# A change to a kernel

A Trainium2 kernel in Tile. Each change is traced through the code before it is run; then its result is given, and at the end why.

## The inputs

From the reference program:

~~~python
D_MODEL = 1024
BATCH = 1
SEQ = 512
DEPTH = 1
CHUNK = 64
HEAD_DIM = 64
N_HEADS_A = 8
N_HEADS_B = 8
WIDTH_A = N_HEADS_A * HEAD_DIM
WIDTH_B = N_HEADS_B * HEAD_DIM
LEFT_CHUNKS = 8
BAND = (LEFT_CHUNKS + 1) * CHUNK
MAX_REL = 128
N_REL = 2 * MAX_REL + 1
SB_BLOCK = 128
N_EXPERTS = 16
N_GROUPS = 4
EXPERTS_PER_GROUP = N_EXPERTS // N_GROUPS
TOP_K = 2
D_EXPERT = 512
ALPHA = (2 * DEPTH) ** 0.25
BETA_INIT = (8 * DEPTH) ** -0.25
LN_EPS = 1e-5
SPLIT_A = 3 * WIDTH_A
SPLIT_B = SPLIT_A + 3 * WIDTH_B
PROJ_COLS = SPLIT_B + 2 * D_MODEL
kernel_name = "hybrid_chunked_relpos_stickbreaking_grouped_moe_deepnorm"
_drawn_inputs = setup_inputs
def setup_inputs(seed: int = 0) -> dict:
    key = jax.random.key(seed)
    ks = jax.random.split(key, 16)
    f32 = jnp.float32
    col_scale = np.ones((PROJ_COLS,), np.float32)
    col_scale[2 * WIDTH_A:3 * WIDTH_A] = BETA_INIT
    col_scale[SPLIT_A + 2 * WIDTH_B:SPLIT_B] = BETA_INIT
    x = jax.random.normal(ks[0], (BATCH, SEQ, D_MODEL), f32)
    w_in = jax.random.normal(ks[1], (DEPTH, D_MODEL, PROJ_COLS), f32) * D_MODEL ** -0.5 * jnp.asarray(col_scale)
    rel_bias = jax.random.normal(ks[2], (DEPTH, N_HEADS_A, N_REL), f32) * 0.1
    w_up_a = jax.random.normal(ks[3], (DEPTH, WIDTH_A, D_MODEL), f32) * WIDTH_A ** -0.5 * BETA_INIT
    w_up_b = jax.random.normal(ks[4], (DEPTH, WIDTH_B, D_MODEL), f32) * WIDTH_B ** -0.5 * BETA_INIT
    w_out = jax.random.normal(ks[5], (DEPTH, D_MODEL, D_MODEL), f32) * D_MODEL ** -0.5 * BETA_INIT
    ln1_g = 1.0 + 0.02 * jax.random.normal(ks[6], (DEPTH, D_MODEL), f32)
    ln1_b = 0.02 * jax.random.normal(ks[7], (DEPTH, D_MODEL), f32)
    w_router = jax.random.normal(ks[8], (D_MODEL, N_EXPERTS), f32) * D_MODEL ** -0.5
    b_router = 0.01 * jax.random.normal(ks[9], (N_EXPERTS,), f32)
    w_gate = jax.random.normal(ks[10], (DEPTH, N_EXPERTS, D_MODEL, D_EXPERT), f32) * D_MODEL ** -0.5 * BETA_INIT
    w_up = jax.random.normal(ks[11], (DEPTH, N_EXPERTS, D_MODEL, D_EXPERT), f32) * D_MODEL ** -0.5 * BETA_INIT
    w_down = jax.random.normal(ks[12], (DEPTH, N_EXPERTS, D_EXPERT, D_MODEL), f32) * D_EXPERT ** -0.5 * BETA_INIT
    ln2_g = 1.0 + 0.02 * jax.random.normal(ks[13], (DEPTH, D_MODEL), f32)
    ln2_b = 0.02 * jax.random.normal(ks[14], (DEPTH, D_MODEL), f32)
    return {"x": x, "w_in": w_in, "rel_bias": rel_bias, "w_up_a": w_up_a, "w_up_b": w_up_b,
            "w_out": w_out, "ln1_g": ln1_g, "ln1_b": ln1_b, "w_router": w_router,
            "b_router": b_router, "w_gate": w_gate, "w_up": w_up, "w_down": w_down,
            "ln2_g": ln2_g, "ln2_b": ln2_b}
def setup_inputs(seed=0):
    import zlib
    import numpy as np
    out = dict(_drawn_inputs(seed))
    spreads = {}
    factors = {'rel_bias': 8.0, 'w_up_a': 4.006, 'b_router': 16.346, 'ln2_g': 7.529, 'ln2_b': 7.885}
    for name, (base, spread) in spreads.items():
        noise = np.random.default_rng([zlib.crc32(name.encode()), seed]).standard_normal(out[name].shape)
        drawn = base * np.exp(spread * noise) if base else spread * noise
        out[name] = __import__('jax').numpy.asarray(drawn.astype(out[name].dtype))
    for name, factor in factors.items():
        out[name] = (out[name] * factor).astype(out[name].dtype)
    return out
~~~

## The kernel

This version passes the check below. Parts that the changes do not touch are left out, as marked.

~~~python
from contextlib import ExitStack
import concourse.bass as bass
import concourse.tile as tile
from concourse import mybir
from concourse._compat import with_exitstack
F32 = mybir.dt.float32
F32R = mybir.dt.float32r
BF = mybir.dt.bfloat16
I32 = mybir.dt.int32
AF = mybir.ActivationFunctionType
OP = mybir.AluOpType
AX = mybir.AxisListType
P = 128
S = 512
D = 1024
KT = D // P
NT = S // P
HD = 64
NE = 16
DE = 512
CAP = 128
ALPHA = 2.0 ** 0.25
EPS = 1e-5
SCALE = HD ** -0.5
NEG = -1.0e30
BIG = 16384
TINY = 2.0 ** -126
NG = 8
NRAW = 22
NRAW3 = 11
AHEAD = 4
RAW1 = 2
EARLY = 2
RING = 4
NXG = 2
LASTP = 180
WARM = 8
WARM2 = 18
NWO1 = 2
@with_exitstack
def kernel_body(ctx: ExitStack, tc: tile.TileContext, xT, x, wq, wv, relr, wupa, wupb, wout,
                      ln1g, ln1b, wrt, brt, gbc, wg, wu, wd, ln2g, ln2b, out):
    nc = tc.nc
    PSUM = bass.MemoryType.PSUM
    def sb(name, bufs=1, side="left"):
        return tc.tile_pool(name=name, bufs=bufs, side=side, reuse_waits="tile")
    def ps(name):
        return tc.tile_pool(name=name, bufs=1, space=PSUM, reuse_waits="tile")
    const = ctx.enter_context(sb("const"))
    ring = ctx.enter_context(sb("ring"))
    dram = ctx.enter_context(tc.tile_pool(name="dram", bufs=1, space=bass.MemoryType.DRAM))
    ctx.enter_context(nc.allow_non_contiguous_dma(reason="row layouts"))
    x1d = dram.tile([S, D], F32, name="x1d")
    accd = dram.tile([S, D], F32, name="accd")
    jp = const.tile([P, P], I32, name="jp")
    nc.gpsimd.iota(jp, pattern=[[1, P]], base=0, channel_multiplier=-1)
    ident = const.tile([P, P], F32, name="ident")
    nc.vector.tensor_scalar(ident, jp, 0.0, None, op0=OP.is_equal)
    identb = const.tile([P, P], BF, name="identb")
    nc.vector.tensor_scalar(identb, jp, 0.0, None, op0=OP.is_equal)
    sbmask = const.tile([P, P], BF, name="sbmask")
    nc.vector.tensor_scalar(sbmask, jp, 0.0, NEG, op0=OP.is_ge, op1=OP.mult)
    tri = const.tile([P, P], BF, name="tri")
    nc.vector.tensor_scalar(tri, jp, 0.0, None, op0=OP.is_gt)
    mhalf = const.tile([P, 1], F32, name="mhalf")
    nc.gpsimd.memset(mhalf, -0.5)
    ones = const.tile([P, P], BF, name="ones")
    nc.gpsimd.memset(ones, 1.0)
    onesf = const.tile([P, P], F32, name="onesf")
    nc.gpsimd.memset(onesf, 1.0)
    slots = const.tile([P, P], F32, name="slots")
    nc.gpsimd.iota(slots, pattern=[[1, P]], base=1, channel_multiplier=0,
                   allow_small_or_imprecise_dtypes=True)
    off4 = const.tile([P, NT], F32, name="off4")
    nc.gpsimd.iota(off4, pattern=[[-P, NT]], base=1, channel_multiplier=0,
                   allow_small_or_imprecise_dtypes=True)
    c4 = const.tile([P, 4], F32, name="c4")
    nc.gpsimd.iota(c4, pattern=[[-1, 4]], base=4, channel_multiplier=0, allow_small_or_imprecise_dtypes=True)
    tie = const.tile([P, 4, 4], F32, name="tie")
    nc.gpsimd.iota(tie, pattern=[[-1, 4], [1, 4]], base=0, channel_multiplier=0, allow_small_or_imprecise_dtypes=True)
    nc.vector.tensor_scalar(tie, tie, 0.0, -TINY, op0=OP.is_lt, op1=OP.mult)
    tokf = const.tile([P, NT, NE], F32, name="tokf")
    nc.gpsimd.iota(tokf, pattern=[[P, NT], [0, NE]], base=BIG, channel_multiplier=1,
                   allow_small_or_imprecise_dtypes=True)
    part = const.tile([P, 1], BF, name="part")
    nc.gpsimd.iota(part, pattern=[[0, 1]], base=0, channel_multiplier=1, allow_small_or_imprecise_dtypes=True)
    aux = const.tile([P, NT], BF, name="aux")
    nc.gpsimd.iota(aux, pattern=[[P, NT]], base=-BIG, channel_multiplier=0,
                   allow_small_or_imprecise_dtypes=True)
    wide = const.tile([P, 512], BF, name="wide")
    nc.vector.memset(wide, 1.0)
    ordered, pe_order = [False], [False]
    def ko(ins):
        pe = pe_order[0] and ins.ins.engine == mybir.EngineType.PE
        return tc.keep_in_program_order(ins) if ordered[0] or pe else ins
    def split_hi(raw, eng="a"):
        hi = ring.tile([P, 1024], F32R, name="whi", bufs=RING)
        lo = ring.tile([P, 1024], F32R, name="wlo", bufs=RING)
        if eng == "a":
            ko(nc.scalar.activation(hi, raw, AF.Copy))
        else:
            ko(nc.vector.tensor_copy(hi, raw))
        return raw, hi, lo
    def split_lo(raw, hi, lo, eng="v"):
        e = nc.vector if eng == "v" else nc.gpsimd
        ko(e.tensor_tensor(lo, raw, hi.bitcast(F32), op=OP.subtract))
        return hi, lo
    def split(raw, eng="a", leng="v"):
        return split_lo(*split_hi(raw, eng), leng)
    def split_w(src):
        raw = raw1.tile([P, 1024], F32, name="raw", bufs=RAW1)
        nc.sync.dma_start(raw, src)
        return split(raw)
    def busy(o, n):
        for _ in range(n):
            ko(nc.tensor.matmul(o, wide[:, :P], wide, start=True, stop=True))
    def mm3(o, ahi, alo, bhi, blo, start, stop):
        ko(nc.tensor.matmul(o, ahi, bhi, start=start, stop=False))
        ko(nc.tensor.matmul(o, ahi, blo, start=False, stop=False))
        ko(nc.tensor.matmul(o, alo, bhi, start=False, stop=stop))
    e_r1 = ExitStack()
    raw1 = e_r1.enter_context(sb("raw1", side="right"))
    e_o = ExitStack()
    opool = e_o.enter_context(sb("o", side="right"))
    e_x = ExitStack()
    xpool = e_x.enter_context(sb("xt", side="right"))
    e_g = ExitStack()
    gpool = e_g.enter_context(sb("gates", side="right"))
    e_at = ExitStack()
    at = e_at.enter_context(sb("at", side="right"))
    aps = e_at.enter_context(ps("aps"))
    xhi = xpool.tile([P, KT, S], F32R, name="xhi")
    xlo = xpool.tile([P, KT, S], F32R, name="xlo")
    VT = []
    OH = [opool.tile([P, 4, S], F32R, name=f"ohi{b}") for b in range(2)]
    OL = [opool.tile([P, 4, S], F32R, name=f"olo{b}") for b in range(2)]
    def load_x(c, first):
        raw = at.tile([P, 1024], F32, name="xr", bufs=2)
        if c == 0:
            w = raw1.tile([P, 1024], F32, name="raw", bufs=RAW1)
            hi = ring.tile([P, 1024], F32R, name="whi", bufs=RING)
            lo = ring.tile([P, 1024], F32R, name="wlo", bufs=RING)
# ... lines 143 to 159 left out
    def values(b):
        VT.append(at.tile([P, NT, 512], F32, name=f"v{b}"))
        acc = [aps.tile([P, 512], F32, name="s" if i < 2 else "tp", bufs=2) for i in range(NT)]
# ... lines 163 to 173 left out
    def project(col, done, psum=None):
        st = {}
        def step(kt):
            if kt == 0:
                st["w"] = split_w(wq[col])
                st["o"] = psum() if psum else aps.tile([P, S], F32, name="pj", bufs=3)
            hi, lo = st["w"]
            cs = slice(kt * P, (kt + 1) * P)
            mm3(st["o"], hi[:, cs], lo[:, cs], xhi[:, kt], xlo[:, kt], kt == 0, kt == KT - 1)
            if kt == KT - 1:
                done(st["o"])
        return [lambda kt=kt: step(kt) for kt in range(KT)]
    def qk_proj(b, pr):
        heads = [[], []]
        sgn = -SCALE if b == 0 else SCALE
        def q_done(pq):
            for h in range(2):
                hs = slice(h * HD, (h + 1) * HD)
                q = at.tile([P, S], F32R, name="q", bufs=4)
                nc.scalar.activation(q[0:HD], pq[hs], AF.Copy, scale=sgn)
                nc.vector.scalar_tensor_tensor(q[HD:P], pq[hs], sgn, q[0:HD].bitcast(F32),
                                               op0=OP.mult, op1=OP.subtract)
                heads[h].append(q)
        def k_done(pk):
            for h in range(2):
                hs = slice(h * HD, (h + 1) * HD)
                k1 = at.tile([P, S], F32R, name="k1", bufs=4)
                k2 = at.tile([P, S], F32R, name="k2", bufs=4)
                for z in range(2):
                    nc.scalar.activation(k1[z * HD:(z + 1) * HD], pk[hs], AF.Copy)
                for z in range(2):
                    nc.vector.tensor_tensor(k2[z * HD:(z + 1) * HD], pk[hs], k1[0:HD].bitcast(F32),
                                            op=OP.subtract)
                heads[h] += [k1, k2]
        return project(12 * b + pr, q_done), project(12 * b + 4 + pr, k_done), heads
    def scores(hd, i, mask):
        q, k1, k2 = hd
        n = (i + 1) * P
        nn = max(n, 256)
        s = aps.tile([P, S], F32, name="s", bufs=2)
        qs = q[:, i * P:(i + 1) * P]
        ko(nc.tensor.matmul(s[:, :nn], qs, k1[:, :nn], start=True, stop=False))
        ko(nc.tensor.matmul(s[:, :nn], qs, k2[:, :nn], start=False, stop=not mask))
        if mask:
            ko(nc.tensor.matmul(s[:, n - P:n], identb, sbmask, start=False, stop=True))
        return s
    class Head:
        def __init__(self, b, pr, h, hd):
            self.b, self.h, self.head, self.hd = b, h, 2 * pr + h, hd
            self.p, self.off = [], 0
        def S(self, i):
            (self.softmax if self.b == 0 else self.sticks)(i)
        def softmax(self, i):
            if i == 0:
                self.tb = at.tile([P, S], F32, name="bt", bufs=2)
# ... lines 229 to 231 left out
                self.st = at.tile([P, 3, NT], F32, name="st", bufs=2)
# ... lines 233 to 235 left out
            l = at.tile([P, S], F32, name="l", bufs=2)
            nc.vector.tensor_tensor_reduce(l[:, :n], s[:, :n], self.tb[:, S - n:], scale=1.0, scalar=-NEG,
                                           op0=OP.add, op1=OP.min, accum_out=st[:, 0, i:i + 1])
            p = at.tile([P, S], F32, name="p", bufs=6)
# ... lines 240 to 244 left out
        def sticks(self, i):
            n = (i + 1) * P
            s = scores(self.hd, i, True)
            kp = at.tile([P, S], F32, name="l", bufs=2)
            nc.scalar.activation(kp[:, :n], s[:, :n], AF.Sigmoid, scale=-1.0)
            bt = at.tile([P, S], F32, name="bt", bufs=2)
            nc.scalar.activation(bt[:, :n], s[:, :n], AF.Sigmoid)
            g = at.tile([P, S], F32, name="g", bufs=2)
            nc.vector.tensor_tensor_scan(g[:, :n][:, ::-1], kp[:, :n][:, ::-1], kp[:, :n][:, ::-1],
                                         1.0, op0=OP.mult, op1=OP.bypass)
            p = at.tile([P, S], F32, name="p", bufs=6)
# ... lines 256 to 258 left out
        def T(self, u):
            if u == 0:
                self.pT = at.tile([P, 1280], F32, name="pT", bufs=2)
            tp = aps.tile([P, S], F32, name="tp", bufs=2)
# ... lines 263 to 272 left out
        def V(self, pv):
            hs = slice(self.h * HD, (self.h + 1) * HD)
            cs = slice(self.head * HD, (self.head + 1) * HD)
            off = 0
            for j in range(NT):
                n = S - j * P
                ko(nc.tensor.matmul(pv[hs, j * P:], VT[self.b][:, j, cs], self.pT[:, off:off + n],
                                    start=j == 0, stop=j == NT - 1))
                off += n
    logits = []
    def gate(c, b, g, psum=None):
        def done(pg):
            if phase[0]:
                nc.scalar.activation(g, pg, AF.Sigmoid)
            else:
                nc.scalar.activation(g, pg, AF.Copy)
                logits.append(g)
        return project(24 + 8 * b + c, done, psum)
    early, queue, phase = {}, [], [0]
    for n in range(NG):
        c, b = divmod(n, 2)
        early[c, b] = gpool.tile([P, S], F32, name=f"ge{n}")
        queue += gate(c, b, early[c, b])
    def run(steps, n=KT):
        for f in steps[:n]:
            f()
        del steps[:n]
    pe_order[0] = True
    pairs = [(b, pr) for b in range(2) for pr in range(4)]
    busy(aps.tile([P, S], F32, name="pv", bufs=1), WARM)
# ... lines 303 to 308 left out
    def products(k):
        b, pr = pairs[k // 2]
        if k % 2 == 0:
            pvs.append(aps.tile([P, S], F32, name="pv", bufs=1))
        heads_[k].V(pvs[-1])
        if k % 2:
            nc.scalar.activation(OH[b][:, pr], pvs[-1], AF.Copy)
            nc.vector.tensor_tensor(OL[b][:, pr], pvs[-1], OH[b][:, pr].bitcast(F32), op=OP.subtract)
    pvs = []
    for k in range(2 * len(pairs)):
# ... lines 319 to 323 left out
        H = Head(b, pr, k % 2, heads[k % 2])
        if k % 2 == 0:
            nxt = None
            if k // 2 + 1 < len(pairs):
                Q, K, nxt = qk_proj(*pairs[k // 2 + 1])
                F = [Q, K]
            else:
                F = [queue, queue]
# ... lines 332 to 367 left out
    e_m = ExitStack()
    keep = ctx.enter_context(sb("keep"))
    raw3 = ctx.enter_context(sb("raw3"))
    x1p = e_m.enter_context(sb("x1"))
    mp = e_m.enter_context(sb("m"))
    mps = e_m.enter_context(ps("mps"))
    xn = [x1p.tile([P, D], F32, name=f"xn{i}") for i in range(NT)]
    lnw = x1p.tile([P, 2, D], F32, name="lnw")
    nc.scalar.dma_start(lnw[:, 0], ln1g.to_broadcast([P, D]))
    nc.scalar.dma_start(lnw[:, 1], ln1b.to_broadcast([P, D]))
    wr = mp.tile([P, KT, NE], F32, name="wr")
    nc.scalar.dma_start(wr, wrt.rearrange("(k p) e -> p k e", p=P))
    gb = mp.tile([P, 2, KT], F32, name="gb")
    nc.scalar.dma_start(gb, gbc)
    br = mp.tile([1, NE], F32, name="br")
    nc.scalar.dma_start(br, brt)
    wrb = mp.tile([P, KT, NE], F32, name="wrb")
# ... lines 385 to 388 left out
    MH, ML = ([raw3.tile([P, KT, P], F32R, name=f"raw{NRAW + 2 * i + n}") for i in range(NT)] for n in range(2))
    rsum = mp.tile([P, 2, NE], F32, name="rsum")
# ... lines 391 to 393 left out
    pgb = mps.tile([P, 2, NE], F32, name="tx")
    nc.tensor.matmul(pgb, onesf, rsum, start=True, stop=True)
    gbw = mp.tile([P, 2, NE], F32, name="gbw")
    nc.vector.tensor_copy(gbw, pgb)
    wo = []
    for c2 in range(KT // 2):
        gates = {}
        for c in (2 * c2, 2 * c2 + 1):
            for b in range(2):
                if (c, b) in early:
                    g = early[c, b]
                else:
                    g = mp.tile([P, S], F32, name=f"g{b}", bufs=2)
                    run(gate(c, b, g, lambda: mps.tile([P, S], F32, name="a", bufs=3)))
                gates[c, b] = g
        for b, wup in enumerate((wupa, wupb)):
            hi, lo = split_w(wup[c2])
            for c in (2 * c2, 2 * c2 + 1):
                g = gates[c, b]
                pu = mps.tile([P, S], F32, name="a", bufs=3)
                for kt in range(4):
                    cs = slice(kt * 256 + (c % 2) * P, kt * 256 + (c % 2) * P + P)
                    mm3(pu, hi[:, cs], lo[:, cs], OH[b][:, kt], OL[b][:, kt], kt == 0, kt == 3)
                nc.vector.tensor_tensor(g, g, pu, op=OP.mult)
        if c2 == 3:
            wo = [split_w(wout[0, c]) for c in range(NWO1)]
        for c in (2 * c2, 2 * c2 + 1):
            m = gates[c, 0]
            nc.vector.tensor_tensor(m, m, gates[c, 1], op=OP.add)
            for i in range(NT):
                ts = slice(i * P, (i + 1) * P)
                nc.scalar.activation(MH[i][:, c], m[:, ts], AF.Copy)
                nc.vector.tensor_tensor(ML[i][:, c], m[:, ts], MH[i][:, c].bitcast(F32), op=OP.subtract)
    e_g.close()
    e_x.close()
    e_o.close()
    e_r1.close()
    rawp = ctx.enter_context(sb("raw2", side="right"))
    mp2 = e_m.enter_context(sb("m2"))
    loaded, nbig = [], [0]
    nwo = 8 - NWO1
    rota = [*range(nwo, NRAW), *range(nwo), *range(NRAW, NRAW + NRAW3)]
    def slot(n):
        return n if n < nwo else rota[(n - nwo) % len(rota)]
    def place(n, dt=F32):
        return (rawp if n < NRAW else raw3 if n < NRAW + 8 else raw4).tile([P, 1024], dt, name=f"raw{n}")
    def big(dt=F32):
        n = slot(nbig[0])
        nbig[0] += 1
        return place(n, dt)
    def load2(src):
        raw = big()
        nc.sync.dma_start(raw, src)
        return raw
# ... lines 448 to 450 left out
    for e in range(NE + 1):
# ... lines 452 to 456 left out
        stream += gu[AHEAD:]
    def prefetch(hold=False):
        n = len(loaded)
        if n < len(stream):
            raw = big()
            if hold:
                ko(nc.gpsimd.memset(raw[0:1, 0:1], 0.0))
            o = raw if len(stream[n].shape) == 2 else raw.rearrange("p (k f) -> p k f", k=2)
            ko(nc.sync.dma_start(o, stream[n]))
            loaded.append(raw)
    used = []
    def next_w(hi=False):
        n = len(used)
        k = n % 12
        if hi:
            used.append(n)
            return split_hi(loaded[n])
        pool = n < LASTP and k in (1, 4, 7, 10)
        r = split(loaded[n], "v" if k == 7 and n > 8 else "a", "g" if pool else "v")
        used.append(n)
        if n >= 4:
            prefetch()
        return r
    po = [mps.tile([P, 512], F32, name="o", bufs=4) for _ in range(NT)]
    for c in range(4):
        hi, lo = wo[c]
# ... lines 483 to 488 left out
    stt = [mp.tile([P, 4 if i == NT - 1 else 2, 6], F32, name=f"lnst{i}") for i in range(NT)]
    def residual(i, hs, po):
        ko(nc.vector.scalar_tensor_tensor(xn[i][:, hs], xn[i][:, hs], ALPHA, po, op0=OP.mult, op1=OP.add))
        w = 256 if i == NT - 1 else 512
        for k in range(hs.start // w, hs.stop // w):
            ko(nc.vector.bn_stats(stt[i][:, k], xn[i][:, k * w:(k + 1) * w]))
    h0, h1 = slice(0, 512), slice(512, D)
    q2, q3 = slice(512, 768), slice(768, D)
# ... lines 497 to 499 left out
    for _ in range(NRAW):
        prefetch()
    def small(name, dt=F32):
        return mp.tile([P, NT, NE], dt, name=name)
    lofs = small("lofs")
    lg = keep.tile([P, NT, NE], F32, name="lg")
    mb = keep.tile([P, NT, NE], BF, name="mb")
    pos = keep.tile([P, NT, NE], F32, name="pos")
    vmax = keep.tile([P, NT], F32, name="vmax")
    rs = keep.tile([P, NT], F32, name="rs")
    idx = keep.tile([P, NE], I32, name="idx")
    lp = mps.tile([P, 2, NT, NE], F32, name="tx")
    mvs = []
    def bc(t, n):
        return t[:, :, None].to_broadcast([P, NT, n])
    xts = {}
    def router_t(i, hf, a=0, b=4):
        tp = mps.tile([P, 512], F32, name="a", bufs=3)
        for k in range(a, b):
            kt = 4 * hf + k
            ko(nc.tensor.transpose(tp[:, k * P:(k + 1) * P], xn[i][:, kt * P:(kt + 1) * P], ident))
        if a == 0:
            xts[i, hf] = mp.tile([P, 512], F32, name=f"g{hf}", bufs=2)
        cs = slice(a * P, b * P)
        ko(nc.scalar.activation(xts[i, hf][:, cs], tp[:, cs], AF.Copy))
    def router_m(i, hf, a=0, b=4):
        for k in range(a, b):
            ko(nc.tensor.matmul(lp[:, hf, i], xts[i, hf][:, k * P:(k + 1) * P], wr[:, 4 * hf + k],
                                start=k == 0, stop=k == 3))
    def norm_stats(i):
        mv = mp.tile([P, 4], F32, name="lnmv", bufs=4)
        mvs.append(mv)
        ko(nc.vector.bn_aggr(mv[:, 0:2], stt[i].rearrange("p a b -> p (a b)")))
        ko(nc.vector.tensor_scalar(mv[:, 1:2], mv[:, 1:2], EPS, None, op0=OP.add))
        ko(nc.gpsimd.tensor_tensor(rs[:, i:i + 1], mv[:, 1:2], mhalf, op=OP.pow))
    def offset_mean(i):
        ko(nc.vector.scalar_tensor_tensor(lofs[:, i], gbw[:, 0], mvs[i][:, 0:1], lp[:, 0, i],
                                          op0=OP.mult, op1=OP.subtract))
    def offsets(i):
        mv = mvs[i]
        ko(nc.vector.tensor_tensor(mv[:, 2:3], mv[:, 1:2], rs[:, i:i + 1], op=OP.mult))
        ko(nc.vector.scalar_tensor_tensor(lofs[:, i], gbw[:, 1], mv[:, 2:3], lofs[:, i],
                                          op0=OP.mult, op1=OP.subtract))
    x1s = []
    def norm(i):
        mv = mvs[i]
        ko(nc.vector.scalar_tensor_tensor(mv[:, 3:4], mv[:, 0:1], -1.0, rs[:, i:i + 1], op0=OP.mult, op1=OP.mult))
        ko(nc.scalar.activation(xn[i], xn[i], AF.Identity, bias=mv[:, 3:4], scale=rs[:, i:i + 1]))
        for k, op in enumerate((OP.mult, OP.add)):
            for hs in (h0, h1):
                ko(nc.gpsimd.tensor_tensor(xn[i][:, hs], xn[i][:, hs], lnw[:, k, hs], op=op))
    def store(d, i, hs=slice(0, D)):
        ko(nc.sync.dma_start(d[i * P:(i + 1) * P, hs], x1s[i][:, hs]))
    pp = mps.tile([P, NT, NE], F32, name="o", bufs=4)
    def route(i):
        v = lg[:, i].rearrange("p (g e) -> p g e", g=4)
        ko(nc.vector.tensor_tensor_reduce(lg[:, i], lp[:, 1, i], lofs[:, i], scale=1.0, scalar=NEG,
                                          op0=OP.add, op1=OP.max, accum_out=vmax[:, i:i + 1]))
        gm, en, og, d, c, rk = (mp.tile([P] + sh, F32, name=n, bufs=2) for n, sh in (
            ("gm", [4]), ("en", [4]), ("og", [4]), ("d", [4, 4, 4]), ("c", [4, 4, 4]), ("rk", [4, 4])))
        kk = mp.tile([P, 1], F32, name="kk", bufs=2)
        ko(nc.vector.tensor_reduce(gm, v, axis=AX.X, op=OP.max))
        ko(nc.vector.tensor_tensor(d, v[:, :, None, :].to_broadcast([P, 4, 4, 4]),
                                   v[:, :, :, None].to_broadcast([P, 4, 4, 4]), op=OP.subtract))
        ko(nc.vector.scalar_tensor_tensor(en, gm, vmax[:, i:i + 1], c4, op0=OP.is_equal, op1=OP.mult))
        ko(nc.vector.tensor_tensor(c, d, tie[:, None].to_broadcast([P, 4, 4, 4]), op=OP.is_gt))
        ko(nc.vector.tensor_reduce(kk, en, axis=AX.X, op=OP.max))
        ko(nc.vector.tensor_reduce(rk, c, axis=AX.X, op=OP.add))
        ko(nc.vector.tensor_scalar(og, en, kk, None, op0=OP.is_equal))
        ko(nc.vector.scalar_tensor_tensor(mb[:, i].rearrange("p (g e) -> p g e", g=4), rk, 2.0,
                                          og[:, :, None].to_broadcast([P, 4, 4]), op0=OP.is_lt, op1=OP.mult))
    def positions(i):
        ko(nc.tensor.matmul(pp[:, i], tri, mb[:, i], start=True, stop=i == 0))
        for j in range(i):
            ko(nc.tensor.matmul(pp[:, i], ones, mb[:, j], start=False, stop=j == i - 1))
        ko(nc.vector.scalar_tensor_tensor(pos[:, i], pp[:, i], 1.0, mb[:, i], op0=OP.add, op1=OP.mult))
    def slot_onehot(e, oh=None, a=0, b=NT):
        if oh is None:
            oh = keep.tile([P, NT, P], BF, name="oh", bufs=2)
        ko(nc.vector.tensor_tensor(oh[:, a:b], slots[:, None, :].to_broadcast([P, b - a, P]),
                                   pos[:, a:b, e:e + 1].to_broadcast([P, b - a, P]), op=OP.is_equal))
        return oh
    def slot_rows(e, oh, pi):
        for i in range(NT):
            ko(nc.tensor.matmul(pi, oh[:, i], part, start=i == 0, stop=False))
            ko(nc.tensor.matmul(pi, oh[:, i], aux[:, i:i + 1], start=False, stop=i == NT - 1))
    def slot_weights(e, oh, pw):
        for i in range(NT):
            ko(nc.tensor.matmul(pw, oh[:, i], wp[:, i, e], start=i == 0, stop=i == NT - 1))
    def slot_tables(a, b, ohs, psum, tag):
        pi = psum.tile([P, b - a, 4], F32, **tag)
        for e in range(a, b):
            oh = ohs[e] if ohs else lateoh
            if not ohs:
                slot_rows(e, oh, pi[:, e - a, 0:1])
            slot_weights(e, oh, pi[:, e - a, 1:4])
        if not ohs:
            ko(nc.vector.tensor_scalar(idx[:, a:b], pi[:, :, 0], float(BIG), None, op0=OP.add))
        ko(nc.vector.tensor_reduce(wsl[:, a:b], pi[:, :, 1:4], axis=AX.X, op=OP.add))
    lateoh = None
    p2 = {}
    def out_proj(i, a, b, cols=slice(0, 512)):
        if a == 0 and cols.start == 0:
            p2[i] = mps.tile([P, 512], F32, name="o", bufs=4)
        for kt in range(a, b):
            hi, lo = wo[kt // 2]
            ws = slice((kt % 2) * 512 + cols.start, (kt % 2) * 512 + cols.stop)
            mm3(p2[i][:, cols], MH[i][:, kt], ML[i][:, kt], hi[:, ws], lo[:, ws], kt == 0, kt == KT - 1)
        if b == KT:
            residual(i, slice(512 + cols.start, 512 + cols.stop), p2[i][:, cols])
    ordered[0] = True
    for i in range(NT - 1):
# ... lines 612 to 624 left out
        else:
            router_m(i - 1, 1)
            offset_mean(i - 1)
            offsets(i - 1)
            route(i - 1)
        out_proj(i, 3, 5)
        if i == 0:
            router_m(1, 0)
            router_t(2, 0)
        elif i == 1:
            router_t(3, 0)
        out_proj(i, 5, 7)
        if i < 2:
            router_m(2 + i, 0)
        out_proj(i, 7, KT)
        norm_stats(i)
        if i:
            positions(i - 1)
        for n in range(EARLY):
            prefetch()
    ohs = [slot_onehot(e, None, 0, 2) for e in range(2)]
    x1s.append(mp2.tile([P, D], F32, name="x1o"))
    ca, cb = slice(0, 256), slice(256, 512)
    out_proj(3, 0, 4, ca)
    router_t(2, 1)
    norm(2)
    store(x1d, 2)
    store(accd, 2)
    out_proj(3, 4, 6, ca)
    router_m(2, 1)
    offset_mean(2)
    offsets(2)
    route(2)
    out_proj(3, 6, KT, ca)
    out_proj(3, 0, 4, cb)
    router_t(3, 1, 0, 2)
    out_proj(3, 4, 6, cb)
    positions(2)
    for e in range(2):
        slot_onehot(e, ohs[e], 2, 3)
    out_proj(3, 6, KT, cb)
    router_m(3, 1, 0, 2)
    norm_stats(3)
    router_t(3, 1, 2, 4)
    offset_mean(3)
    x3 = x1s[3]
    for hs in (h0, h1):
        ko(nc.vector.scalar_tensor_tensor(x3[:, hs], xn[3][:, hs], mvs[3][:, 0:1], lnw[:, 0, hs],
                                          op0=OP.subtract, op1=OP.mult))
    router_m(3, 1, 2, 4)
    ko(nc.vector.scalar_tensor_tensor(x3[:, q3], x3[:, q3], rs[:, 3:4], lnw[:, 1, q3], op0=OP.mult, op1=OP.add))
    for hs in (h0, q2):
        ko(nc.scalar.activation(x3[:, hs], x3[:, hs], AF.Copy, scale=rs[:, 3:4]))
        ko(nc.gpsimd.tensor_tensor(x3[:, hs], x3[:, hs], lnw[:, 1, hs], op=OP.add))
    for hs in (h0, h1):
        store(x1d, 3, hs)
    offsets(3)
    route(3)
    positions(3)
    xgb = [keep.tile([P, D], F32, name=f"xg{j}") for j in range(NXG)]
    for t in xgb:
        nc.gpsimd.memset(t, 0.0)
    def gather(e):
        ko(nc.gpsimd.indirect_dma_start(
            out=xgb[e % NXG], out_offset=None, in_=x1d,
            in_offset=bass.IndirectOffsetOnAxis(ap=idx[:, e:e + 1], axis=0),
            bounds_check=S - 1, oob_is_err=False))
    pis = []
    for e in range(2):
        slot_onehot(e, ohs[e], 3, 4)
        pis.append(mps.tile([P, 1], F32, name="o", bufs=4))
        slot_rows(e, ohs[e], pis[e])
    for e in range(2):
        ko(nc.vector.tensor_scalar(idx[:, e:e + 1], pis[e], float(BIG), None, op0=OP.add))
        gather(e)
    pre = [next_w(hi=True) for _ in range(4)]
    for n in range(EARLY):
        prefetch(n == 0)
        if n == 0:
            store(accd, 3)
    pr = keep.tile([P, NT, NE], F32, name="pr")
    ko(nc.vector.tensor_tensor(pr, lg, bc(vmax, NE), op=OP.subtract))
    ko(nc.vector.tensor_tensor(pr, pr, bc(rs, NE), op=OP.mult))
    ko(nc.scalar.activation(pr, pr, AF.Exp))
    pc = mps.tile([P, NE], F32, name="o", bufs=4)
    for i in range(NT):
        ko(nc.tensor.matmul(pc, ones, mb[:, i], start=i == 0, stop=i == NT - 1))
    busy(mps.tile([P, 512], F32, name="a", bufs=3), WARM2)
    ci = keep.tile([P, 1], I32, name="ci")
    cm = mp.tile([P, 1], F32, name="cm")
    for n in range(2):
        split_lo(*pre[n], "v")
    ko(nc.vector.tensor_reduce(cm, pc, axis=AX.X, op=OP.max))
    ko(nc.vector.tensor_copy(ci, cm))
    e_m.close()
    raw4 = ctx.enter_context(sb("raw4"))
    ep = ctx.enter_context(sb("ep"))
    eps_ = ctx.enter_context(ps("eps"))
    for n in range(NRAW3 + 4 - NT * EARLY):
        prefetch()
    for n in range(2, 4):
        split_lo(*pre[n], "g")
    cnt = nc.values_load(ci[0:1, 0:1], min_val=0, max_val=S)
    wet = keep.tile([P, NE, NT], F32, name="wet")
    wp = keep.tile([P, NT, NE, 3], BF, name="wp")
    wsl = keep.tile([P, NE], F32, name="wsl")
    def token_weights():
        sm = ep.tile([P, NT, 1], F32, name="sm")
        rest = wet.rearrange("p e t -> p t e")
        for k, out in enumerate((pr, rest)):
            ko(nc.vector.tensor_reduce(sm, pr, axis=AX.X, op=OP.add))
            ko(nc.vector.reciprocal(sm, sm))
            ko(nc.vector.scalar_tensor_tensor(out, pr, (1.0, 1.0 / ALPHA)[k], sm.to_broadcast([P, NT, NE]),
                                              op0=OP.mult, op1=OP.mult))
            if k == 0:
                ko(nc.vector.tensor_tensor(pr, pr, mb, op=OP.mult))
        for k in range(3):
            ko(nc.vector.tensor_copy(wp[:, :, :, k], rest))
            if k < 2:
                new = ep.tile([P, NT, NE], F32, name=f"rest{k}")
                ko(nc.vector.tensor_tensor(new, rest, wp[:, :, :, k], op=OP.subtract))
                rest = new
    xgt = {}
    def transpose_x(e, hf):
        gh, gl = xgt[e, hf] = [ep.tile([P, 4, P], F32R, name=n, bufs=3) for n in ("gh", "gl")]
        xg = xgb[e % NXG]
        tp = eps_.tile([P, 512], F32, name="tx")
        for k in range(4):
            kt = 4 * hf + k
            ko(nc.tensor.transpose(tp[:, k * P:(k + 1) * P], xg[:, kt * P:(kt + 1) * P], ident))
        t3_ = tp.rearrange("p (k t) -> p k t", k=4)
        ko(nc.scalar.activation(gh, t3_, AF.Copy))
        ko(nc.vector.tensor_tensor(gl, t3_, gh.bitcast(F32), op=OP.subtract))
    def weights():
        return pre.pop(0)[-2:]
    def ahead():
        if len(used) < len(stream) and len(pre) < RING - 1:
            pre.append(next_w())
    def down(e, hh, hl):
        py = [eps_.tile([P, 512], F32, name=f"py{j}") for j in range(2)]
        def mm(c, hf, hi, lo):
            ws = slice(hf * 512, (hf + 1) * 512)
            mm3(py[hf], hh[:, c], hl[:, c], hi[:, ws], lo[:, ws], c == 0, c == 3)
        if e == NE - 1:
            yh, yl = big(F32R), big(F32R)
            w4 = []
            for hf in range(2):
                for c in range(4):
                    if hf == 0:
                        w4.append(weights())
                    mm(c, hf, *w4[c])
                    if hf == 0:
# ... lines 777 to 788 left out
        y = ep.tile([P, D], F32, name="y")
        for hf in range(2):
# ... lines 791 to 794 left out
    def general():
        names = [slot(nbig[0] + n) for n in range(6)]
        nbig[0] += 6
        def at_(n, shape=None):
            t = place(names[n])
            return t if shape is None else t[:, :shape[0] * shape[1]].rearrange("p (k t) -> p k t", k=shape[0])
        with tc.If(cnt > CAP):
            ov = ep.tile([P, NT, NE], F32, name="ov")
            nc.vector.tensor_scalar(ov, pos, float(CAP), -float(BIG), op0=OP.is_gt, op1=OP.mult)
            nc.vector.tensor_tensor(ov, ov, tokf, op=OP.add)
            oi = ep.tile([P, NE, NT], I32, name="oi")
            nc.vector.tensor_copy(oi.rearrange("p e t -> p t e"), ov)
            oid = dram.tile([P, NE, NT], I32, name="oid")
            nc.gpsimd.dma_start(oid, oi)
            wed = dram.tile([P, NE, NT], F32, name="wed")
            nc.gpsimd.dma_start(wed, wet)
            with tc.For_i(0, NE, 1) as ei:
                oe = ep.tile([P, 1, NT], I32, name="oe")
                nc.gpsimd.dma_start(oe, oid[:, bass.ds(ei, 1)])
                we = ep.tile([P, 1, NT], F32, name="we")
                nc.gpsimd.dma_start(we, wed[:, bass.ds(ei, 1)])
                for i in range(NT):
# ... lines 817 to 819 left out
                    for hf in range(2):
                        tp = eps_.tile([P, 512], F32, name="tx")
# ... lines 822 to 825 left out
                    gu = [eps_.tile([P, DE], F32, name=f"py{j}") for j in range(2)]
# ... lines 827 to 837 left out
                    tp = eps_.tile([P, 512], F32, name="tx")
# ... lines 839 to 843 left out
                    for hf in range(2):
                        yp = eps_.tile([P, 512], F32, name="th")
                        for c in range(2):
# ... lines 847 to 850 left out
                            for k in range(2):
                                nc.tensor.matmul(yp, ht[:, 2 * c + k], wt[:, k],
                                                 start=c + k == 0, stop=c + k == 2)
                        nc.scalar.activation(y[:, hf * 512:(hf + 1) * 512], yp, AF.Copy,
                                             scale=we[:, 0, i:i + 1])
                    nc.gpsimd.indirect_dma_start(
                        out=accd, out_offset=bass.IndirectOffsetOnAxis(ap=oe[:, 0, i:i + 1], axis=0),
                        in_=y, in_offset=None, bounds_check=S - 1, oob_is_err=False,
                        compute_op=OP.add)
    def hidden_t(h):
        tp = eps_.tile([P, 512], F32, name="th")
        for k in range(4):
            ko(nc.tensor.transpose(tp[:, k * P:(k + 1) * P], h[:, k * P:(k + 1) * P], ident))
        hh = ep.tile([P, 4, P], F32R, name="hh")
        hl = ep.tile([P, 4, P], F32R, name="hl")
        t3_ = tp.rearrange("p (k t) -> p k t", k=4)
        ko(nc.scalar.activation(hh, t3_, AF.Copy))
        ko(nc.vector.tensor_tensor(hl, t3_, hh.bitcast(F32), op=OP.subtract))
        return hh, hl
    lnw2, base = [], []
    def final_loads():
        for src in (ln2g, ln2b):
            lnw2.append(big())
            nc.sync.dma_start(lnw2[-1], src.to_broadcast([P, D]))
        gid = ep.tile([P, NT + 1], F32, name="gid")
        ko(nc.vector.tensor_copy(gid[:, NT:], idx[:, NE - 1:]))
        ko(nc.vector.tensor_scalar(gid[:, :NT], off4, gid[:, NT:], None, op0=OP.add))
        for i in range(NT):
            ko(nc.vector.tensor_scalar(sel[:, i * P:(i + 1) * P], slots, gid[:, i:i + 1], None, op0=OP.is_equal))
    def final_base():
        for i in range(NT):
            base.append(big())
            nc.sync.dma_start(base[i], accd[i * P:(i + 1) * P])
    sel = ep.tile([P, S], F32R, name="sel")
    transpose_x(0, 0)
    for e in range(NE):
        pgu = [eps_.tile([P, DE], F32, name=n, bufs=2) for n in ("pg", "pu")]
        for c in range(8):
# ... lines 889 to 897 left out
            if e == 0 and c == 3:
                slot_tables(0, 2, ohs, eps_, dict(name="th"))
                lateoh = slot_onehot(2)
            if e == 0 and c == 5:
                slot_tables(2, 3, {}, eps_, dict(name="th"))
            if c == 6 and late:
                slot_tables(e + 3, e + 4, {}, eps_, dict(name="th"))
# ... lines 905 to 910 left out
            if c == 7:
                h = ep.tile([P, DE], F32, name="h")
# ... lines 913 to 917 left out
            if c == (3 if e else 5) and late:
                lateoh = slot_onehot(e + 3)
            if c == (3 if e else 5) and e + 2 < NE:
                gather(e + 2)
            if e == NE - 1 and c == 5:
                ordered[0] = False
                general()
                ordered[0] = True
                final_base()
    hid = hidden_t(h)
    yhl = down(NE - 1, *hid)
    pf, mvs, xos = {}, [], []
    def combine(i, hf):
        ws = slice(hf * 512, (hf + 1) * 512)
        pf[i, hf] = eps_.tile([P, 512], F32, name=("pg", "pu")[hf], bufs=2)
        for n in range(2):
            ko(nc.tensor.matmul(pf[i, hf], sel[:, i * P:(i + 1) * P], yhl[n][:, ws], start=n == 0, stop=n == 1))
    def norm_add(i, hf):
        ws = slice(hf * 512, (hf + 1) * 512)
        if hf == 0:
            mvs.append(ep.tile([P, 8], F32, name="mv", bufs=4))
        mv = mvs[i]
        ko(nc.vector.tensor_tensor_reduce(base[i][:, ws], pf[i, hf], base[i][:, ws], scale=1.0, scalar=0.0,
                                          op0=OP.add, op1=OP.add, accum_out=mv[:, hf:hf + 1]))
    def norm_square(i):
        mv = mvs[i]
        ko(nc.vector.tensor_scalar(mv[:, 2:3], mv[:, 0:1], mv[:, 1:2], -1.0 / D, op0=OP.add, op1=OP.mult))
        sq = big()
        for hf in range(2):
            ws = slice(hf * 512, (hf + 1) * 512)
            ko(nc.scalar.activation(sq[:, ws], base[i][:, ws], AF.Square, bias=mv[:, 2:3],
                                    accum_out=mv[:, 3 + hf:4 + hf]))
    def norm_gain(i):
        xos.append(big())
        ko(nc.vector.scalar_tensor_tensor(xos[i], base[i], mvs[i][:, 2:3], lnw2[0], op0=OP.add, op1=OP.mult))
    def norm_dev(i):
        mv = mvs[i]
        ko(nc.vector.tensor_tensor(mv[:, 5:6], mv[:, 3:4], mv[:, 4:5], op=OP.add))
        ko(nc.vector.tensor_scalar(mv[:, 5:6], mv[:, 5:6], 1.0 / D, EPS / ALPHA ** 2, op0=OP.mult, op1=OP.add))
        ko(nc.gpsimd.tensor_tensor(mv[:, 6:7], mv[:, 5:6], mhalf, op=OP.pow))
        ko(nc.scalar.activation(xos[i], xos[i], AF.Copy, scale=mv[:, 6:7]))
    def norm_out(i):
        xo = xos[i]
        for hf in range(2):
            ws = slice(hf * 512, (hf + 1) * 512)
            ko((nc.gpsimd if i < 2 else nc.vector).tensor_tensor(xo[:, ws], xo[:, ws], lnw2[1][:, ws], op=OP.add))
        nc.sync.dma_start(out[i * P:(i + 1) * P], xo)
# ... lines 965 to 996 left out
def kernel(x, w_in, rel_bias, w_up_a, w_up_b, w_out, ln1_g, ln1_b, w_router, b_router,
# ... lines 998 to 1009 left out
    def up(a):
        return c(a[0].reshape(4, P, 4, 256).transpose(2, 1, 0, 3)).reshape(4, P, 1024)
# ... lines 1012 to 1021 left out
    for name, a in host.items():
        arrays[f"in_{name}_dram"] = a
        args.append(nc.dram_tensor(f"in_{name}_dram", a.shape, mybir.dt.from_np(a.dtype),
                                   kind="ExternalInput").ap())
    args.append(nc.dram_tensor("out_0_dram", (S, D), F32, kind="ExternalOutput").ap())
# ... lines 1027 to 1031 left out
~~~

## The check

Each version is built for the chip and then run in the instruction-level simulator with its race detector on. The run must end, and the outputs must be finite and agree with the reference within bounds. A version can fail by a data race, a semaphore race, a deadlock, NaN or inf, wrong values, a read of memory that it has not written, or a refusal by the build. The simulator fills memory that was never written with NaN and refuses most reads of bytes that still belong to an earlier tile. Tile gives a tile its slot at its first write; tiles of one tag take their slots in the order in which the code first writes them, while other ready work may be reordered; a deadlock over slots is found when the kernel is built. The race detector takes semaphore waits and drains, with what follows from them, as order. Queue order serves between TensorE's matmuls and transposes, except in the row-tile case below; on another engine it does not order a compute instruction's write after an earlier compute instruction's read, whatever the distance. It also counts as data races, when nothing orders them, two engines on one PSUM bank and 32-partition quadrant, reads included; two matmuls from different row tiles of one tiling mode into one bank and quadrant; and two Pool instructions in which different Q7 cores both read or both write the same 16 partitions, the cores being counted from each operand's start partition. A wait on an engine's compute instruction covers its earlier compute instructions. Most reads of SBUF or PSUM bytes last written under another tensor's name are refused, padding included.

## Change 1, to the kernel above

~~~diff
--- before.py
+++ after.py
@@ -26,7 +26,7 @@
 BIG = 16384
 TINY = 2.0 ** -126
 NG = 8
-NRAW = 22
+NRAW = 23
 NRAW3 = 11
 AHEAD = 4
 RAW1 = 2
@@ -34,8 +34,7 @@
 RING = 4
 NXG = 2
 LASTP = 180
-WARM = 8
-WARM2 = 18
+WARM = 16
 NWO1 = 2
 @with_exitstack
 def kernel_body(ctx: ExitStack, tc: tile.TileContext, xT, x, wq, wv, relr, wupa, wupb, wout,
@@ -87,7 +86,7 @@
     aux = const.tile([P, NT], BF, name="aux")
     nc.gpsimd.iota(aux, pattern=[[P, NT]], base=-BIG, channel_multiplier=0,
                    allow_small_or_imprecise_dtypes=True)
-    wide = const.tile([P, 512], BF, name="wide")
+    wide = const.tile([P, 256], BF, name="wide")
     nc.vector.memset(wide, 1.0)
     ordered, pe_order = [False], [False]
     def ko(ins):
@@ -113,7 +112,7 @@
         return split(raw)
     def busy(o, n):
         for _ in range(n):
-            ko(nc.tensor.matmul(o, wide[:, :P], wide, start=True, stop=True))
+            ko(nc.tensor.matmul(o[:, :256], wide[:, :P], wide, start=True, stop=True))
     def mm3(o, ahi, alo, bhi, blo, start, stop):
         ko(nc.tensor.matmul(o, ahi, bhi, start=start, stop=False))
         ko(nc.tensor.matmul(o, ahi, blo, start=False, stop=False))
@@ -429,7 +428,6 @@
     e_o.close()
     e_r1.close()
     rawp = ctx.enter_context(sb("raw2", side="right"))
-    mp2 = e_m.enter_context(sb("m2"))
     loaded, nbig = [], [0]
     nwo = 8 - NWO1
     rota = [*range(nwo, NRAW), *range(nwo), *range(NRAW, NRAW + NRAW3)]
@@ -545,9 +543,11 @@
         mv = mvs[i]
         ko(nc.vector.scalar_tensor_tensor(mv[:, 3:4], mv[:, 0:1], -1.0, rs[:, i:i + 1], op0=OP.mult, op1=OP.mult))
         ko(nc.scalar.activation(xn[i], xn[i], AF.Identity, bias=mv[:, 3:4], scale=rs[:, i:i + 1]))
+        for hs in (h0, h1):
+            norm_affine(i, hs, nc.gpsimd if i < 2 or hs == h0 else nc.vector)
+    def norm_affine(i, hs, eng):
         for k, op in enumerate((OP.mult, OP.add)):
-            for hs in (h0, h1):
-                ko(nc.gpsimd.tensor_tensor(xn[i][:, hs], xn[i][:, hs], lnw[:, k, hs], op=op))
+            ko(eng.tensor_tensor(xn[i][:, hs], xn[i][:, hs], lnw[:, k, hs], op=op))
     def store(d, i, hs=slice(0, D)):
         ko(nc.sync.dma_start(d[i * P:(i + 1) * P, hs], x1s[i][:, hs]))
     pp = mps.tile([P, NT, NE], F32, name="o", bufs=4)
@@ -579,10 +579,10 @@
         ko(nc.vector.tensor_tensor(oh[:, a:b], slots[:, None, :].to_broadcast([P, b - a, P]),
                                    pos[:, a:b, e:e + 1].to_broadcast([P, b - a, P]), op=OP.is_equal))
         return oh
-    def slot_rows(e, oh, pi):
-        for i in range(NT):
+    def slot_rows(e, oh, pi, nt=NT):
+        for i in range(nt):
             ko(nc.tensor.matmul(pi, oh[:, i], part, start=i == 0, stop=False))
-            ko(nc.tensor.matmul(pi, oh[:, i], aux[:, i:i + 1], start=False, stop=i == NT - 1))
+            ko(nc.tensor.matmul(pi, oh[:, i], aux[:, i:i + 1], start=False, stop=i == nt - 1))
     def slot_weights(e, oh, pw):
         for i in range(NT):
             ko(nc.tensor.matmul(pw, oh[:, i], wp[:, i, e], start=i == 0, stop=i == NT - 1))
@@ -640,90 +640,120 @@
         norm_stats(i)
         if i:
             positions(i - 1)
-        for n in range(EARLY):
-            prefetch()
+        if i < 2:
+            for n in range(EARLY):
+                prefetch()
     ohs = [slot_onehot(e, None, 0, 2) for e in range(2)]
-    x1s.append(mp2.tile([P, D], F32, name="x1o"))
+    xgb = [keep.tile([P, D], F32, name=f"xg{j}") for j in range(NXG)]
+    for t in xgb:
+        ko(nc.gpsimd.memset(t, 0.0))
+    def gather(e, rows=None, n=S):
+        ko(nc.gpsimd.indirect_dma_start(
+            out=xgb[e % NXG], out_offset=None, in_=x1d[:n],
+            in_offset=bass.IndirectOffsetOnAxis(ap=idx[:, e:e + 1] if rows is None else rows, axis=0),
+            bounds_check=n - 1, oob_is_err=False))
+    x3 = big()
+    x1s.append(x3)
     ca, cb = slice(0, 256), slice(256, 512)
     out_proj(3, 0, 4, ca)
     router_t(2, 1)
-    norm(2)
-    store(x1d, 2)
-    store(accd, 2)
     out_proj(3, 4, 6, ca)
     router_m(2, 1)
     offset_mean(2)
     offsets(2)
     route(2)
+    norm(2)
+    store(x1d, 2)
     out_proj(3, 6, KT, ca)
+    p2[3] = mps.tile([P, 512], F32, name="o", bufs=4)
     out_proj(3, 0, 4, cb)
+    positions(2)
+    slot_onehot(0, ohs[0], 2, 3)
     router_t(3, 1, 0, 2)
     out_proj(3, 4, 6, cb)
-    positions(2)
-    for e in range(2):
-        slot_onehot(e, ohs[e], 2, 3)
+    pia = mps.tile([P, 1], F32, name="o", bufs=4)
+    slot_rows(0, ohs[0], pia, NT - 1)
+    idxa = keep.tile([P, 1], I32, name="idxa")
+    ko(nc.vector.tensor_scalar(idxa, pia, float(BIG), None, op0=OP.add))
+    gather(0, idxa, S - P)
+    prefetch(True)
+    for n in range(EARLY - 1):
+        prefetch()
     out_proj(3, 6, KT, cb)
     router_m(3, 1, 0, 2)
     norm_stats(3)
     router_t(3, 1, 2, 4)
+    pre = [next_w(hi=True)]
     offset_mean(3)
-    x3 = x1s[3]
-    for hs in (h0, h1):
+    def norm_mean(hs):
         ko(nc.vector.scalar_tensor_tensor(x3[:, hs], xn[3][:, hs], mvs[3][:, 0:1], lnw[:, 0, hs],
                                           op0=OP.subtract, op1=OP.mult))
-    router_m(3, 1, 2, 4)
-    ko(nc.vector.scalar_tensor_tensor(x3[:, q3], x3[:, q3], rs[:, 3:4], lnw[:, 1, q3], op0=OP.mult, op1=OP.add))
-    for hs in (h0, q2):
+    def norm_rest(hs):
         ko(nc.scalar.activation(x3[:, hs], x3[:, hs], AF.Copy, scale=rs[:, 3:4]))
         ko(nc.gpsimd.tensor_tensor(x3[:, hs], x3[:, hs], lnw[:, 1, hs], op=OP.add))
-    for hs in (h0, h1):
         store(x1d, 3, hs)
+    norm_mean(h0)
+    router_m(3, 1, 2, 4)
+    norm_rest(h0)
     offsets(3)
     route(3)
+    pre.append(next_w(hi=True))
+    norm_mean(h1)
+    norm_rest(h1)
     positions(3)
-    xgb = [keep.tile([P, D], F32, name=f"xg{j}") for j in range(NXG)]
-    for t in xgb:
-        nc.gpsimd.memset(t, 0.0)
-    def gather(e):
-        ko(nc.gpsimd.indirect_dma_start(
-            out=xgb[e % NXG], out_offset=None, in_=x1d,
-            in_offset=bass.IndirectOffsetOnAxis(ap=idx[:, e:e + 1], axis=0),
-            bounds_check=S - 1, oob_is_err=False))
-    pis = []
+    oh3 = keep.tile([P, P], F32, name="oh3")
+    ko(nc.vector.tensor_scalar(oh3, slots, pos[:, 3, 0:1], None, op0=OP.is_equal))
+    for n in range(2):
+        split_lo(*pre[n], "v")
+    def first_x(hf, tp):
+        for k in range(4):
+            fs = slice((4 * hf + k) * P, (4 * hf + k + 1) * P)
+            ko(nc.tensor.matmul(tp[:, k * P:(k + 1) * P], xgb[0][:, fs], ident, start=True, stop=False))
+            ko(nc.tensor.matmul(tp[:, k * P:(k + 1) * P], x3[:, fs], oh3, start=False, stop=True))
+    e_m.close()
+    raw4 = ctx.enter_context(sb("raw4"))
+    ep = ctx.enter_context(sb("ep"))
+    eps_ = ctx.enter_context(ps("eps"))
+    xgt = {}
+    def transpose_x(e, hf):
+        gh, gl = xgt[e, hf] = [ep.tile([P, 4, P], F32R, name=n, bufs=3) for n in ("gh", "gl")]
+        xg = xgb[e % NXG]
+        tp = eps_.tile([P, 512], F32, name="tx")
+        if e == 0:
+            first_x(hf, tp)
+        for k in range(4 if e else 0):
+            kt = 4 * hf + k
+            ko(nc.tensor.transpose(tp[:, k * P:(k + 1) * P], xg[:, kt * P:(kt + 1) * P], ident))
+        t3_ = tp.rearrange("p (k t) -> p k t", k=4)
+        ko(nc.scalar.activation(gh, t3_, AF.Copy))
+        ko(nc.vector.tensor_tensor(gl, t3_, gh.bitcast(F32), op=OP.subtract))
+    transpose_x(0, 0)
+    pre += [next_w(hi=True) for _ in range(2)]
+    store(accd, 2)
+    store(accd, 3)
+    for n in range(NRAW3 + 3 - (NT - 1) * EARLY):
+        prefetch()
+    slot_onehot(1, ohs[1], 2, 3)
     for e in range(2):
         slot_onehot(e, ohs[e], 3, 4)
-        pis.append(mps.tile([P, 1], F32, name="o", bufs=4))
-        slot_rows(e, ohs[e], pis[e])
+    pi2 = eps_.tile([P, 2], F32, name="th")
     for e in range(2):
-        ko(nc.vector.tensor_scalar(idx[:, e:e + 1], pis[e], float(BIG), None, op0=OP.add))
-        gather(e)
-    pre = [next_w(hi=True) for _ in range(4)]
-    for n in range(EARLY):
-        prefetch(n == 0)
-        if n == 0:
-            store(accd, 3)
+        slot_rows(e, ohs[e], pi2[:, e:e + 1])
+    ko(nc.vector.tensor_scalar(idx[:, 0:2], pi2, float(BIG), None, op0=OP.add))
+    gather(1)
+    for n in range(2, 4):
+        split_lo(*pre[n], "g")
     pr = keep.tile([P, NT, NE], F32, name="pr")
     ko(nc.vector.tensor_tensor(pr, lg, bc(vmax, NE), op=OP.subtract))
     ko(nc.vector.tensor_tensor(pr, pr, bc(rs, NE), op=OP.mult))
     ko(nc.scalar.activation(pr, pr, AF.Exp))
-    pc = mps.tile([P, NE], F32, name="o", bufs=4)
+    pc = eps_.tile([P, NE], F32, name="th")
     for i in range(NT):
         ko(nc.tensor.matmul(pc, ones, mb[:, i], start=i == 0, stop=i == NT - 1))
-    busy(mps.tile([P, 512], F32, name="a", bufs=3), WARM2)
     ci = keep.tile([P, 1], I32, name="ci")
-    cm = mp.tile([P, 1], F32, name="cm")
-    for n in range(2):
-        split_lo(*pre[n], "v")
+    cm = keep.tile([P, 1], F32, name="cm")
     ko(nc.vector.tensor_reduce(cm, pc, axis=AX.X, op=OP.max))
     ko(nc.vector.tensor_copy(ci, cm))
-    e_m.close()
-    raw4 = ctx.enter_context(sb("raw4"))
-    ep = ctx.enter_context(sb("ep"))
-    eps_ = ctx.enter_context(ps("eps"))
-    for n in range(NRAW3 + 4 - NT * EARLY):
-        prefetch()
-    for n in range(2, 4):
-        split_lo(*pre[n], "g")
     cnt = nc.values_load(ci[0:1, 0:1], min_val=0, max_val=S)
     wet = keep.tile([P, NE, NT], F32, name="wet")
     wp = keep.tile([P, NT, NE, 3], BF, name="wp")
@@ -744,17 +774,6 @@
                 new = ep.tile([P, NT, NE], F32, name=f"rest{k}")
                 ko(nc.vector.tensor_tensor(new, rest, wp[:, :, :, k], op=OP.subtract))
                 rest = new
-    xgt = {}
-    def transpose_x(e, hf):
-        gh, gl = xgt[e, hf] = [ep.tile([P, 4, P], F32R, name=n, bufs=3) for n in ("gh", "gl")]
-        xg = xgb[e % NXG]
-        tp = eps_.tile([P, 512], F32, name="tx")
-        for k in range(4):
-            kt = 4 * hf + k
-            ko(nc.tensor.transpose(tp[:, k * P:(k + 1) * P], xg[:, kt * P:(kt + 1) * P], ident))
-        t3_ = tp.rearrange("p (k t) -> p k t", k=4)
-        ko(nc.scalar.activation(gh, t3_, AF.Copy))
-        ko(nc.vector.tensor_tensor(gl, t3_, gh.bitcast(F32), op=OP.subtract))
     def weights():
         return pre.pop(0)[-2:]
     def ahead():
@@ -867,11 +886,13 @@
         ko(nc.scalar.activation(hh, t3_, AF.Copy))
         ko(nc.vector.tensor_tensor(hl, t3_, hh.bitcast(F32), op=OP.subtract))
         return hh, hl
-    lnw2, base = [], []
+    lnw2, base, sels = [], [], []
     def final_loads():
         for src in (ln2g, ln2b):
             lnw2.append(big())
             nc.sync.dma_start(lnw2[-1], src.to_broadcast([P, D]))
+        sels.append(big(F32R))
+        sel = sels[0]
         gid = ep.tile([P, NT + 1], F32, name="gid")
         ko(nc.vector.tensor_copy(gid[:, NT:], idx[:, NE - 1:]))
         ko(nc.vector.tensor_scalar(gid[:, :NT], off4, gid[:, NT:], None, op0=OP.add))
@@ -881,8 +902,6 @@
         for i in range(NT):
             base.append(big())
             nc.sync.dma_start(base[i], accd[i * P:(i + 1) * P])
-    sel = ep.tile([P, S], F32R, name="sel")
-    transpose_x(0, 0)
     for e in range(NE):
         pgu = [eps_.tile([P, DE], F32, name=n, bufs=2) for n in ("pg", "pu")]
         for c in range(8):
@@ -931,7 +950,7 @@
         ws = slice(hf * 512, (hf + 1) * 512)
         pf[i, hf] = eps_.tile([P, 512], F32, name=("pg", "pu")[hf], bufs=2)
         for n in range(2):
-            ko(nc.tensor.matmul(pf[i, hf], sel[:, i * P:(i + 1) * P], yhl[n][:, ws], start=n == 0, stop=n == 1))
+            ko(nc.tensor.matmul(pf[i, hf], sels[0][:, i * P:(i + 1) * P], yhl[n][:, ws], start=n == 0, stop=n == 1))
     def norm_add(i, hf):
         ws = slice(hf * 512, (hf + 1) * 512)
         if hf == 0:
~~~

### Trace

1. The diff, in order.
- `NRAW` 22 to 23: one more 4 KiB slot in raw2; the names of MH/ML and the wrap of `rota` move.
- `WARM` 16, `WARM2` gone, `wide` halved, `busy` writes `o[:, :256]`.
- Pool m2 and tile x1o go; `x3 = big()`.
- `norm` calls the new `norm_affine`, partly on VectorE.
- `slot_rows` gains `nt`.
- The third trip of the loop loses its two prefetches.
- `xgb` moves up; `gather` gains `rows, n`; new `idxa`, `pia`, `oh3`; `p2[3]` is bound twice.
- `first_x` replaces the transposes for expert 0.
- `e_m.close()` moves before `store(accd, 2)`, `pi2`, `pc`; `transpose_x(0, 0)` moves up to just after it.
- `sel` moves from ep to a rotating slot.

2. Warm-up. `wide[:, :P]` and a 256-column moving operand fit a [P, 256] tile, and 256 fp32 outputs fit one bank. Nothing printed still names `WARM2`. Closed.

3. Space while e_m is open. Against the old version: raw2 +4096, m2 −4096, wide −512, oh3 +512, idxa +32; cm moves from mp to keep, 0 net. Growth is 32 bytes.
Total per partition: const 4064, ring 32768, keep 12576, raw3 32768, x1 24576, raw2 94208, making 200960. Printed mp tiles: 1408 for wr, gb, br, wrb, rsum, gbw; 8192 for g0/g1; 288 for lnst; 256 lofs; 128 lnmv; 1408 for the route temporaries: 11680. Sum 212640, against 212992 for 208 KiB. It fits by 352 bytes on the printed tiles.

4. Space in the expert phase. const 4064, ring 32768, keep 12576, raw3 32768, raw4 (slots 31..33) 12288, raw2 94208: 188672. ep: gh/gl 12288, y 4096, hh/hl 4096, h 2048, sm 32, rest 512, ov/oi 512, oe/we 64, gid 32, mv 128: 23808. Sum 212480, with 512 bytes left, which is what `wide` gave up. Lines of `down` and the loop are left out, so this is not proof; no overflow appears in print.

5. Slot numbers. `nwo` is 6, so `rota` is 6..22, 0..5, 23..33, 34 slots. Six bigs go first (nbig 6), then 23 prefetches take 6..22 and 0..5. Trips i=0 and 1 take 23, 24, 25, 26, which are MH[0], ML[0], MH[1], ML[1]; each follows its `out_proj(i)`. `x3 = big()` is n=33, slot 27, MH[2]'s name. Its last read is in `out_proj(2, 7, KT)`, before x3's first write in `norm_mean(h0)`. Closed by tag order.

6. Could the two prefetches placed before `out_proj(3, 6, KT, cb)` lock up? They take 28 (ML[2], finished) and 29 (MH[3], still to be read by that call). The DMA on SP waits for TensorE. What does TensorE need from SP after that point? The matmuls of `out_proj` read MH, ML and ring tiles only; `store(x1d, 3, ...)` is behind the DMA on SP but feeds nothing that `out_proj` needs. The Pool memset for `hold` touches slot 28 only. No cycle. The old version already held an ordered DMA on a later ordered instruction: its slots 8 and 9 waited for `split_lo(*pre[n], "g")` printed after them.

7. Remaining count. After 29 come `NRAW3 + 3 - (NT - 1) * EARLY` = 8 prefetches: 30, 31, 32, 33, 6, 7, 8, 9. Loads 0..3 sit in 6..9. `split_lo` for 0 and 1 comes earlier; for 2 and 3 it comes later on Pool, after `gather(1)`, which needs x1d stores issued on SP before those DMAs. No cycle. Total 23+4+2+8 = 37 loads, as before. Raw4 is opened before slot 31 is placed.

8. Steady state. `next_w(n)` with n≥4 prefetches load n+33. For n=4 that is load 37, big 44, slot 10, load 4's slot, just split. For n=27 load 60 is big 67, slot 27, x3's. x3's last read is `first_x(1)` under expert 0, far earlier, if the left-out loop line calls `transpose_x(0, 1)` there. From n=28 on, load 61 replaces load 27, already used. At the tail 192 loads end at big 198; lnw2 199, 200; sel 201; general 202..207 replace loads 161..166; base 208..211 replace 167..170; yh, yl replace 171, 172. All are consumed by e=15 c=5 or by `down`.

9. Does the split `p2[3]` lose data? The first tile holds columns 0..255 and is read by `residual` before rebinding. The second is written and read only in `cb`, and kt 0 starts it. Tag o has 4 slots: pp, second p2[3] and pia are live together, with older tiles finished. Closed.

10. Partial gather. `slot_rows(0, ohs[0], pia, NT - 1)` reads oh[:, 0:3]; columns 0..1 come from the first call and 2 from `slot_onehot(0, ohs[0], 2, 3)` after `positions(2)`. A slot with no token gives 0 + 16384, over the bound 383, so it is skipped and keeps the memset zero. aux values such as −16256 are exact in bf16. The gather reads x1d[:384]; `store(x1d, 2)` precedes it and later stores touch rows 384 up, so they are disjoint.

11. `first_x`. xgb[0]ᵀ·ident gives features × slots; x3ᵀ·oh3 adds tile 3's rows, as oh3 is 1 where `pos[:, 3, 0]` equals slot 1..128. Unchosen tokens have pos 0 and match nothing. Both operands are fp32. The groups are sequential: k=1's start clears the bank's bits, but the Trainium skill's PSUM page states that only bits are cleared, not data, and group k=0 is complete. x3 is written in both halves by `norm_mean` and `norm_rest` first.

12. ohs[1] gets 2..3 and 3..4 before `slot_rows(1, ...)`; `pi2` columns are also sequential groups, read once both are complete. idx[:, 0] is then the full index, for scatters. `pi2`, `pc` and the later tables share tag th in code order.

13. Riskiest: `store(accd, 2)` after `e_m.close()`. norm(2) writes xn[2], so x1s[2] must be that x1-pool tile; its append is left out. Has anything taken its bytes? x1 starts where raw4 now starts: xn[0], xn[1], xn[2] lie under slots 31, 32, 33; ep lies over xn[3], lnw and mp. `transpose_x(0, 0)` writes gh and gl in ep, past offset 12288, so not on xn[2]. Slot 33 is first written by a prefetch printed after the store. SP issue order is not relied on for that; the DMA page says completion is not FIFO. The protection is the tile release, which depends on all accessors, the store included, through `reuse_waits="tile"`. Were addresses laid otherwise, gh would wait on a store that needs only xn[2]: still no cycle. Whether the builder objects to an access after the pool's close is not printed.

14. The ring: `pre=[next_w(hi=True)]` waits for wo[0] until `out_proj(3)` ends, and it is printed after it. Four pre tiles match `RING`. `norm_affine` on VectorE reads only SBUF; each half stays on one engine, with tracked dependencies. `sels[0]` is F32R, written by VectorE in columns 0..511 and read in the same. `final_loads` is called on a left-out line; `combine` comes after the loop.

15. Weighing: no printed line yields a cycle, a stale read or wrong values. Residual risks are 512 and 352 bytes of room and step 13's late store. The riskiest new access is that store, closed by the release that waits for every accessor before slot 33's DMA. The forecast is a pass.

Verdict before the run: it passes the check (chance of passing: 70 in 100).

### Result

The version passed the check.

## Why change 1 passed

A near version was refused by the build:

~~~text
ValueError: Not enough space for pool "raw2" with 92 kb per partition, max_allocated=0 in MemoryType.SB. There was 91.6875 kb per partition left
  Pool allocated at kernel.py:431
  line 1047, in kernel: kernel_body(tc, *args)
~~~

From that version to this one (the hunks that bear on the fault; 6 others are left out):

~~~diff
--- before.py
+++ after.py
@@ -88,5 +87,5 @@
     nc.gpsimd.iota(aux, pattern=[[P, NT]], base=-BIG, channel_multiplier=0,
                    allow_small_or_imprecise_dtypes=True)
-    wide = const.tile([P, 512], BF, name="wide")
+    wide = const.tile([P, 256], BF, name="wide")
     nc.vector.memset(wide, 1.0)
     ordered, pe_order = [False], [False]
@@ -114,5 +113,5 @@
     def busy(o, n):
         for _ in range(n):
-            ko(nc.tensor.matmul(o, wide[:, :P], wide, start=True, stop=True))
+            ko(nc.tensor.matmul(o[:, :256], wide[:, :P], wide, start=True, stop=True))
     def mm3(o, ahi, alo, bhi, blo, start, stop):
         ko(nc.tensor.matmul(o, ahi, bhi, start=start, stop=False))
~~~

The tightest place is SBUF room when raw2 opens, while the pools of `e_m` are still open. `NRAW = 23` makes raw2 23 × 4096 = 94208 bytes, 92 KiB per partition. Removing m2, which opened just after raw2, returns 4096 bytes to the peak but none at the moment raw2 opens; `oh3` (512) and `idxa` (32) come in.

The near version had all of that and still had `wide = const.tile([P, 512], BF, name="wide")`, 1024 bytes. The build message gives 91.6875 KiB left for 92, so it lacked 0.3125 KiB, 320 bytes. `wide = const.tile([P, 256], BF, name="wide")` frees 512 bytes, which leaves 192 to spare. `busy` had to follow with `o[:, :256]`, so that the output width agrees with the narrower moving operand. The rule that a pool must fit in what is left comes from the message.

The message names only raw2. On the printed tiles the later ep pool stands 512 bytes under 208 KiB. A 2048-byte `sel` kept in ep would have put it 1536 over, so `sels.append(big(F32R))` likely prevents a second refusal (not run).

The early gather is kept apart from the store of rows 384 and up by `in_=x1d[:n]` with n = 384. The near version never reached the simulator, so it tests nothing about this gather.

The trace in hindsight. The forecast was right. Step 3 decided it: it counted "wide −512" and summed the left-side and right-side pools. Its "It fits by 352 bytes on the printed tiles" recounts correctly (212992 − 212640), but the message puts the true room at 192 bytes, so 160 bytes lie outside the printed tiles. One detail of step 14 is false: the last printed read of wo[0] is in `out_proj(3, 0, 4, cb)`, since `wo[kt // 2]` is wo[0] only for kt 0 and 1, so `pre=[next_w(hi=True)]` need not wait for wo[0] until `out_proj(3)` ends; the conclusion does not change. Step 4 is also a sum of printed tiles only. Step 8 takes 192 loads and the place of `final_loads` from left-out lines. Step 13 assumes the left-out append for `x1s[2]` and left open whether a tile may be read after its pool closes; the pass settles that the builder and the simulator accept `store(accd, 2)` there, and nothing about the chip. It called that store the riskiest access, while the only shown failure was space.

To carry over. When a change adds a 4 KiB slot to a nearly full SBUF, add up every open pool in bytes at the moment each pool opens, small constants included: here halving one 1024-byte constant turned a 320-byte shortage into 192 bytes of room.
